# A change to a kernel

A Trainium2 kernel in raw Bass. Each change is traced through the code before it is run; then its result is given, and at the end why.

## The inputs

From the reference program:

~~~python
D_MODEL = 1024
BATCH = 1
SEQ = 512
DEPTH = 1
GRID_W = 64
CTX_LEN = 256
D_MIX = D_MODEL
D_FOURIER = D_MIX // 2
FOURIER_GROUPS = 4
FOURIER_GD = D_FOURIER // FOURIER_GROUPS
D_RG = D_MIX - D_FOURIER
RG_HEADS = 8
RG_HD = D_RG // RG_HEADS
D_IN = D_FOURIER + 2 * D_RG
CONV_W = 4
CONV_PAD_LO = 2
CONV_PAD_HI = CONV_W - 1 - CONV_PAD_LO
RG_C = 8.0
N_EXPERTS = 32
TOP_K = 4
D_FF = D_MODEL
SWIGLU_LIMIT = 7.0
SWIGLU_ALPHA = 1.702
MOE_BLOCK = 256
N_MOD = 6
EPS = 1e-6
kernel_name = 'hybrid_fourier_rglru_moe_dit'
_drawn_inputs = setup_inputs
def setup_inputs(seed: int = 0) -> dict:
    key = jax.random.key(seed)
    ks = jax.random.split(key, 32)
    def nrm(k, shape, scale):
        return jax.random.normal(k, shape, jnp.float32) * scale
    u = jax.random.uniform(ks[14], (DEPTH, 2, D_RG), jnp.float32, 0.9, 0.999)
    a0 = u ** (1.0 / RG_C)
    rg_lam = jnp.log(a0) - jnp.log1p(-a0)
    return {
        'x': nrm(ks[0], (BATCH, SEQ, D_MODEL), 1.0),
        'c': nrm(ks[1], (BATCH, D_MODEL), 1.0),
        'ctx': nrm(ks[2], (BATCH, CTX_LEN, D_MODEL), 1.0),
        'c_ctx': nrm(ks[3], (D_MODEL,), 1.0),
        'w_mod': nrm(ks[4], (DEPTH, D_MODEL, N_MOD * D_MODEL), 0.5 * D_MODEL ** -0.5),
        'b_mod': nrm(ks[5], (DEPTH, N_MOD * D_MODEL), 0.02),
        'g_norm_mix': 1.0 + nrm(ks[6], (DEPTH, D_MODEL), 0.02),
        'g_norm_ffn': 1.0 + nrm(ks[7], (DEPTH, D_MODEL), 0.02),
        'w_in': nrm(ks[8], (DEPTH, D_MODEL, D_IN), D_MODEL ** -0.5),
        'w_fourier': nrm(ks[9], (DEPTH, FOURIER_GROUPS, FOURIER_GD, FOURIER_GD), FOURIER_GD ** -0.5),
        'conv_w': nrm(ks[10], (DEPTH, CONV_W, D_RG), CONV_W ** -0.5),
        'conv_b': nrm(ks[11], (DEPTH, D_RG), 0.02),
        'rg_w_a': nrm(ks[12], (DEPTH, 2, RG_HEADS, RG_HD, RG_HD), RG_HD ** -0.5),
        'rg_b_a': nrm(ks[13], (DEPTH, 2, D_RG), 0.02),
        'rg_w_x': nrm(ks[15], (DEPTH, 2, RG_HEADS, RG_HD, RG_HD), RG_HD ** -0.5),
        'rg_b_x': nrm(ks[16], (DEPTH, 2, D_RG), 0.02),
        'rg_lam': rg_lam,
        'g_out_fourier': 1.0 + nrm(ks[17], (DEPTH, D_FOURIER), 0.02),
        'g_out_rg': 1.0 + nrm(ks[18], (DEPTH, D_RG), 0.02),
        'w_out': nrm(ks[19], (DEPTH, D_MIX, D_MODEL), D_MIX ** -0.5),
        'w_router': nrm(ks[20], (DEPTH, D_MODEL, N_EXPERTS), D_MODEL ** -0.5),
        'b_router': nrm(ks[21], (DEPTH, N_EXPERTS), 0.01),
        'w_gate_up': nrm(ks[22], (DEPTH, N_EXPERTS, D_MODEL, 2 * D_FF), D_MODEL ** -0.5),
        'b_gate_up': nrm(ks[23], (DEPTH, N_EXPERTS, 2 * D_FF), 0.01),
        'w_down': nrm(ks[24], (DEPTH, N_EXPERTS, D_FF, D_MODEL), D_FF ** -0.5),
        'b_down': nrm(ks[25], (DEPTH, N_EXPERTS, D_MODEL), 0.01),
        'g_final': 1.0 + nrm(ks[26], (D_MODEL,), 0.02),
    }
def setup_inputs(seed=0):
    import zlib
    import numpy as np
    out = dict(_drawn_inputs(seed))
    spreads = {}
    factors = {'g_norm_mix': 5.076,
     'g_norm_ffn': 3.339,
     'rg_b_a': 8.0,
     'rg_b_x': 8.0,
     'g_out_fourier': 6.766,
     'g_out_rg': 7.54,
     'b_router': 21.202,
     'b_gate_up': 22.649,
     'b_down': 64.0,
     'g_final': 7.827}
    for name, (base, spread) in spreads.items():
        noise = np.random.default_rng([zlib.crc32(name.encode()), seed]).standard_normal(out[name].shape)
        drawn = base * np.exp(spread * noise) if base else spread * noise
        out[name] = jnp.asarray(drawn.astype(out[name].dtype))
    for name, factor in factors.items():
        out[name] = (out[name] * factor).astype(out[name].dtype)
    return out
~~~

## The kernel

This version passes the check below. Parts that the changes do not touch are left out, as marked.

~~~python
import numpy as np
import concourse.bass as bass
from concourse import mybir
from contextlib import ExitStack
F32 = mybir.dt.float32
F32R = mybir.dt.float32r
BF16 = mybir.dt.bfloat16
I32 = mybir.dt.int32
U32 = mybir.dt.uint32
ALU = mybir.AluOpType
ACT = mybir.ActivationFunctionType
AX = mybir.AxisListType
P = 128
D = 1024
KD = D // P
NL, NC = 512, 256
TL, TC = NL // P, NC // P
DF = 512
DR = 512
GT = DF // P
RT = DR // P
# ... lines 22 to 25 left out
CH = 512
# ... lines 27 to 29 left out
CG = 2
# ... lines 31 to 42 left out
KB = 1024
COLS = {}
# ... lines 45 to 48 left out
    COLS[_name] = (_at, _at + _n)
    _at += _n
NCOL = _at
# ... lines 52 to 88 left out
def build(nc, x, ctx, w_mod, b_mod, w_in, w_fourier, rg_w_a, rg_w_x, w_out, w_router, b_router,
          wgu, bias_rows, wd, g_norm_ffn, g_final, cols, cst, dft, out):
    h_dram = nc.dram_tensor("h_rows", (NL, D), F32, kind="Internal").ap()
    y_dram = nc.dram_tensor("out_parts", (NL * CG, YW), F32, kind="Internal").ap()
    with ExitStack() as stack:
        base = 16512
        RING = base
        SLOT = [RING + 16 * KB * i for i in range(6)]
        ZA = RING + 96 * KB
        ZB = ZA + 24 * KB
        ZD = ZB + 22 * KB
        ZX = ZD + 32 * KB
        SM = ZX + 16 * KB
        SBUF_END = 229344
        def at(name, shape, off, dt=F32):
            return nc.alloc_sbuf_tensor_at(name, shape, dt, offset=off)
# ... lines 105 to 111 left out
        ps = stack.enter_context(nc.psum_tensor("ps", [P, 8, 512], F32))
        def sem(name):
            return stack.enter_context(nc.semaphore(name))
        wm_first = [at("wm_0", [P, 2, 2 * D], ZD), at("wm_1", [P, 2, 2 * D], ZD + 16 * KB),
                    at("wm_2", [P, 2, 2 * D], SLOT[3]), at("wm_3", [P, 2, 2 * D], SLOT[4])]
        wm_rest = [at("wm_a", [P, KD, CH], ZD), at("wm_b", [P, KD, CH], ZD + 16 * KB)]
        x_in = at("x_in", [P, TL, D], ZX)
        c_in = at("c_in", [P, TC, D], ZB)
        xs_c = at("xs_c", [P, TC, D], ZB + 8 * KB)
        junk = at("junk", [P, D], ZB + 16 * KB)
        wf = at("wf", [P, GT, P], ZB + 20 * KB)
        xs_l = at("xs_l", [P, TL, D], SLOT[5])
        win = [at(f"win_{i}", [P, KD, CH], SLOT[(4, 1, 2)[i]]) for i in range(3)]
        hT_l = at("hT_l", [P, KD, NL], ZA)
        hT_c = at("hT_c", [P, KD, NC], ZA + 16 * KB)
        hT_l_hi = at("hT_l_hi", [P, KD, NL], SLOT[0], F32R)
        hT_l_lo = at("hT_l_lo", [P, KD, NL], ZA, F32R)
        hT_c_hi = at("hT_c_hi", [P, KD, NC], SLOT[5], F32R)
        hT_c_lo = at("hT_c_lo", [P, KD, NC], ZA + 16 * KB, F32R)
        win_hi = [at(f"win_hi_{i}", [P, KD, P], SLOT[3] + 4 * KB * i, F32R) for i in range(4)]
        win_lo = [at(f"win_lo_{i}", [P, KD, CH], SLOT[(4, 1, 2)[i]], F32R) for i in range(3)]
        gnf = at("gnf", [P, D], SLOT[5] + 12 * KB)
        bc = at("bc", [P, 4, D], ZX)
        mod_rows = at("mod_rows", [2, 2 * D], ZB)
        fold = [at("f_even", [P, GT, NL // 2], SLOT[5]), at("f_odd", [P, GT, NL // 2], SLOT[5] + 4 * KB)]
# ... lines 137 to 143 stand in the diff
        cv = at("cv", [P, NX - 3], ZB + 6400)
        NB = NC + NL
        xc = at("xc", [P, RT, NB], ZB + 9600)
        gelu = at("gelu", [P, RT, NL], ZA + 16 * KB)
        Am = at("Am", [P, 2, RT, NB], SLOT[0])
        Um = at("Um", [P, 2, RT, NB], SLOT[1] + 8 * KB)
        Rm = at("Rm", [P, RT, NB], SLOT[3])
# ... lines 151 to 160 stand in the diff
        hT2 = [at(f"hT2_{i}", [P, KD, P], SLOT[5] + 4 * KB * i) for i in range(2)]
        junk2 = at("junk2", [P, D], SLOT[5] + 8 * KB)
        RA = ZX
        lg = at("lg", [P, TL, NE], RA)
        ex = at("ex", [P, TL, NE], RA + 512)
        msk = at("msk", [P, TL, NE], RA + 1536)
# ... lines 167 to 175 left out
        lgT = at("lgT", [NE, NL], RA + 5 * KB)
# ... lines 177 to 184 left out
        ring = at("ring", [P, NR, CK, 2, HF], SLOT[0])
        window = [at(f"window_{i}", [P, CK, 2, HF], w) for i, w in enumerate((ZD, ZD + 8 * KB, ZD + 16 * KB, ZD + 24 * KB))]
        xg = at("xg", [P, D], ZB + 16 * KB)
        bias_raw = at("bias_raw", [P, 3 * CH], ZB + 14 * KB)
        bias_w = at("bias_w", [P, 3 * CH], ZB + 8 * KB, F32R)
        gfin = at("gfin", [P, D], ZX + 8 * KB)
        osb = at("osb", [P, YW], ZB + 20 * KB)
# ... lines 192 to 196 left out
        xT = at("xT", [P, KD, M], ZB + 14 * KB)
        y_sb = at("y_sb", [P, TL, D], SLOT[0])
        o_sb = at("o_sb", [P, TL, D], SLOT[2])
        junk3 = at("junk3", [P, D], SLOT[3])
# ... lines 201 to 203 left out
        pc = small("pc", [P, NCOL])
        MM = at("MM", [P, GT, 2, P], SLOT[5] + 12 * KB)
# ... lines 206 to 211 left out
        rsf = small("rsf", [P, 4, TL])
# ... lines 213 to 238 left out
        def col(name):
            a, b = COLS[name]
            return pc[:, a:b]
        def const(name):
            a, b = CST[name]
            return csb[:, a:b]
        ident, ones = const("ident"), const("ones")
        shift_col = sh[:, :, 0:1]
        ffn_gate = bc[:, 3, 0:YW]
        item_no = const("slot")[:, 0:NI]
        wm_v = w_mod.rearrange("(k p) n -> p k n", p=P)
        win_v = w_in.rearrange("(k p) n -> p k n", p=P)
        wo_v = w_out.rearrange("(k p) n -> p k n", p=P)
        rows = lambda a: a.rearrange("(t p) d -> p t d", p=P)
        names = """ld_cols ld_cst ld_wf ld_ctx ld_x ld_wm0 ld_wm1 ld_wm2 ld_wm3 ld_win0 ld_win1 ld_win2 ld_wbd
            ld_zm0 ld_zm1 ld_bc ld_gnf ld_wo0 ld_wo1 ld_wr ld_bias dve_step act_step
            bias_hi csil_ready mod_done mod_copied mod_turned zeroed t_done t_by_act t_by_dve
# ... lines 256 to 263 stand in the diff
            gate_free lg_turned dve_u slot_used moved_a moved_b meta_done at_done xt_done
            bias_used held g_ready act_ready sel_ready idx_ready cur_ready pick_ready s_sig aT_ready
            xT_ready o_copied gathered scattered ssq_out
            rt_out out_ready stored"""
        S = {n: sem(n) for n in names.split()}
        w_ld = [sem(f"w_loaded_{c}") for c in range(NCH)]
        def load_chunk(sp, c, e, p):
            s = bass.ds((p * NCH + c) & (NR - 1), 1)
            src = wgu[e, c, :, :] if c < NGU else wd[e, c - NGU, :, :]
            sp.dma_start(ring[:, s, :, :, :].rearrange("p s k g n -> p (s k g n)"), src).then_inc(w_ld[c], 16)
# ... lines 274 to 276 left out
        ROW_SUMS = (0, 1, 4, 5, 6, 7)
# ... lines 278 to 283 left out
        def pair(i):
            return ps[:, 2 * i:2 * i + 2, :].rearrange("p b n -> p (b n)")
# ... lines 286 to 292 left out
        def fourier_pair(t):
            return pair((2, 3, 1, 2)[t])
# ... lines 295 to 300 left out
        def _(sp):
            def load(dst, src, name, n=16):
                sp.dma_start(dst, src).then_inc(S[name], 16)
            load(pc[:, :], cols, "ld_cols")
            load(csb[:, :], cst, "ld_cst")
            load(c_in[:, :, :], rows(ctx), "ld_ctx")
            load(x_in[:, :, :], rows(x), "ld_x")
            for i in range(4):
                load(wm_first[i][:, :, :], wm_v[:, 2 * i:2 * i + 2, 0:2 * D], f"ld_wm{i}")
            load(win[1][:, :, :], win_v[:, :, CH:2 * CH], "ld_win1")
            load(wf[:, :, :], w_fourier.rearrange("g i j -> i g j"), "ld_wf")
            sp.wait_ge(S["zeroed"], BC_ZERO)
            load(bc[0:1, :, :].rearrange("p a d -> p (a d)"), b_mod[2 * D:6 * D].partition_broadcast(1), "ld_bc")
            for i in range(8):
# ... lines 315 to 318 left out
                load(wm_rest[i % 2][:, :, :], wm_v[:, :, (4 + i) * CH:(5 + i) * CH], f"ld_zm{i % 2}")
                if i == 1:
                    load(win[2][:, :, :], win_v[:, :, 2 * CH:3 * CH], "ld_win2")
                    sp.wait_ge(S["zeroed"], WBD_ZERO)
                    for a, w in enumerate((rg_w_a, rg_w_x)):
                        v = w.rearrange("d (t s) i j -> s i (d t) j", s=2)
                        for h in range(2):
                            load(wbd[64 * h:64 * h + 64, a, :, 64 * h:64 * h + 64], v[h], "ld_wbd")
                if i == 2:
                    sp.wait_ge(S["mod_done"], 4)
                    load(win[0][:, :, :], win_v[:, :, 0:CH], "ld_win0")
                    load(wr[:, :, :], w_router.rearrange("(k p) e -> p k e", p=P), "ld_wr")
                    load(br[0:NE, 0:1], b_router.rearrange("(e o) -> e o", o=1), "ld_wr")
            sp.wait_ge(S["z_ready"], 7)
            load(wo[0][:, :, :], wo_v[:, 0:4, :], "ld_wo0")
            sp.wait_ge(S["f_done"], GT)
            load(dft_sb[:, 0, :, :], dft[0].rearrange("(m p) n -> p m n", p=P), "ld_wf")
            load(dft_sb[:, 1, :, :], dft[1].rearrange("(m p) n -> p m n", p=P), "ld_wf")
            sp.wait_ge(S["y_done"], 4)
# ... lines 338 to 362 stand in the diff
            sp.wait_ge(S["h_stored"], 16 * TL)
            sp.wait_ge(S["gathered"], 16)
            load_chunk(sp, 8, 0, 0)
            load_chunk(sp, 9, 0, 0)
            sp.wait_ge(S["table_ready"], 1)
# ... lines 368 to 370 left out
            def load_expert(i, ahead, ahead_of_last):
                e = sp.value_load(order_i[0:1, bass.ds(i, 1)], min_val=0, max_val=NE - 1)
                for c in range(NCH):
# ... lines 374 to 380 left out
                    load_chunk(sp, c, e, i)
# ... lines 382 to 386 left out
            load(gfin[:, :], g_final.partition_broadcast(P), "ld_gnf")
# ... lines 388 to 396 left out
        def _(pool):
            nc.gpsimd.memset(wbd[:, :, :, :], 0.0).then_inc(S["zeroed"], 1)
            pool.wait_ge(S["ld_cst"], 16)
            nc.gpsimd.tensor_copy(beforeb[:, :], const("before"))
            nc.gpsimd.tensor_copy(onesb[:, :], ones).then_inc(S["bf_ready"], 1)
            pool.wait_ge(S["xs_ready"], TC + TL)
            nc.gpsimd.memset(bc[:, :, :], 0.0).then_inc(S["zeroed"], 1)
            def win_part(j):
                pool.wait_ge(S["win_hi_ready"], j + 1)
                raw, hi, lo = win_tile(j)
                nc.gpsimd.tensor_tensor(lo, raw, hi[:, :, :].bitcast(F32), ALU.subtract).then_inc(S["win_lo_ready"], 1)
# ... lines 408 to 410 left out
            for i in range(2):
                nc.gpsimd.memset(xp[i][:, 0:PAD_LO], 0.0)
                nc.gpsimd.memset(xp[i][:, PAD_LO + NC:PAD_LO + NC + 3], 0.0)
# ... lines 414 to 418 left out
            for k in range(KD):
                pool.wait_ge(S["hc_t"], k + 1)
                last = nc.gpsimd.tensor_tensor(hT_c_lo[:, k, :], hT_c[:, k, :], hT_c_hi[:, k, :].bitcast(F32), ALU.subtract)
# ... lines 422 to 424 left out
            for n in range(2 * RT):
                d, t = n // RT, n % RT
                pool.wait_ge(S["a_ready"], n + 1)
                if n == 0:
                    pool.wait_ge(S["conv_done"], RT)
                if n >= 2:
                    pool.wait_ge(S["w_ready"], n - 1)
# ... lines 432 to 439 stand in the diff
            pool.wait_ge(S["bias_hi"], 1)
            nc.gpsimd.tensor_tensor(bias_w[P // 2:P, :], bias_raw[P // 2:P, :], bias_w[P // 2:P, :].bitcast(F32),
                                    ALU.subtract).then_inc(S["bias_ready"], 1)
            pool.wait_ge(S["bias_ready"], 1)
            nc.gpsimd.memset(xg[:, :], 0.0).then_inc(S["xg_zero"], 1)
            pool.wait_ge(S["xg_zero"], 1)
            pool.wait_ge(S["h_stored"], 16 * TL)
            last_row = pool.to_reg(NL - 1)
            last_part = pool.to_reg(NL * CG - 1)
# ... lines 449 to 453 left out
            pool.wait_ge(S["x2_ready"], TL)
            pool.dma_start(y_dram.rearrange("(t p j) d -> p t (j d)", p=P, j=CG), xl[:, :, :]).then_inc(S["scattered"], 16)
            pool.wait_ge(S["table_ready"], 1)
            n = pool.value_load(n_items[0:1, 0:1], min_val=NE, max_val=NI)
            def scatter(b):
                pool.wait_ge(S["cur_ready"], b + 1)
                pool.wait_ge(S["o_copied"], b + 1)
# ... lines 461 to 470 left out
                        pool.wait_ge(S["xt_done"], b + 1)
                        pool.nop(nofuse=True)
                        gather()
                    with pool.If(b == n):
                        scatter(b)
# ... lines 476 to 481 stand in the diff
            def norm(t0, t1, src, name):
                act.wait_ge(S[name], 16)
                for t in range(t0, t1):
                    if t:
                        act.wait_ge(S["ssq_in"], t)
                    A(junk[:, :], src[:, t - t0, :], ACT.Square, accum_out=ss[:, t:t + 1]).then_inc(S["ssq_in"], 1)
                act.wait_ge(S["ssq_in"], t1)
                A(ss[:, t0:t1], ss[:, t0:t1], ACT.Sqrt, bias=const("eps"), scale=1.0 / D).then_inc(S["root_in"], 1)
            act.wait_ge(S["ld_cst"], 16)
            norm(0, TC, c_in, "ld_ctx")
            norm(TC, TC + TL, x_in, "ld_x")
            def evac_T(u):
                act.wait_ge(S["t_done"], u + 1)
                A(T_unit(u), ps[:, u % 4, :], ACT.Copy).then_inc(S["t_by_act"], 1)
            for u in range(0, TU, 2):
                evac_T(u)
            def win_part(j):
# ... lines 499 to 504 left out
                raw, hi, lo = win_tile(j)
                A(hi[:, :, :], raw, ACT.Copy).then_inc(S["win_hi_ready"], 1)
# ... lines 507 to 511 left out
            for k in range(KD):
                A(hT_l_hi[:, k, :], hT_l[:, k, :], ACT.Identity, bias=sh[:, k, 0:1], scale=sc[:, k, 0:1]).then_inc(S["hl_by_act"], 1)
            for k in range(KD):
                A(hT_c_hi[:, k, :], hT_c[:, k, :], ACT.Identity, bias=sh[:, k, 1:2], scale=sc[:, k, 1:2]).then_inc(S["hc_hi"], 1)
            act.wait_ge(S["zeroed"], EDGES_ZERO)
            for t in range(RT):
# ... lines 518 to 520 left out
                A(xp[t % 2][:, PAD_LO:PAD_LO + NC], ps[:, t % 2, 0:NC], ACT.Copy)
                A(xp[t % 2][:, NC + 5:NC + 5 + NL], ps[:, 2 + t % 2, :], ACT.Copy).then_inc(S["xr_copied"], 1)
                win_part(4 + t)
            for t in range(RT):
                act.wait_ge(S["gr_done"], t + 1)
                win_part(8 + t)
                A(gelu[:, t, :], ps[:, 4 + t, :], ACT.Gelu_apprx_tanh).then_inc(S["gelu_done"], 1)
            act.wait_ge(S["sp_ready"], 1)
            A(sp_t[:, 2, :], sp_t[:, 1, :], ACT.Exp, scale=-1.0).then_inc(S["sp_ready"], 1)
            for g in range(GT):
                act.wait_ge(S["f_done"], g + 1)
                A(upper[:, g, :], ps[:, 4 + g, NL // 2:], ACT.Copy).then_inc(S["f_upper"], 1)
            for d in range(2):
                for t in range(RT):
                    n = 2 * (RT * d + t)
                    act.wait_ge(S["gate_mm"], n + 1)
                    if d == 1 and t == 0:
                        act.wait_ge(S["root_ready"], RT)
                        act.wait_ge(S["ix_ready"], 2 * RT)
                    A(Rm[:, t, :], pair(n % 2)[:, NC:NC + NB], ACT.Sigmoid,
                      bias=pc[:, COLS["b_a"][0] + RT * d + t:COLS["b_a"][0] + RT * d + t + 1]).then_inc(S["sig_done"], 1)
                    act.wait_ge(S["gate_mm"], n + 2)
                    A(Um[:, d, t, :], pair((n + 1) % 2)[:, NC:NC + NB], ACT.Sigmoid,
                      bias=pc[:, COLS["b_x"][0] + RT * d + t:COLS["b_x"][0] + RT * d + t + 1]).then_inc(S["sig_done"], 1)
                if d == 0:
                    act.wait_ge(S["sp_ready"], 3)
                for t in range(RT):
                    m = RT * d + t
                    act.wait_ge(S["sig_done"], 2 * m + 1)
                    A(Am[:, d, t, :], Rm[:, t, :], ACT.Exp, scale=nsp[:, 0, m:m + 1]).then_inc(S["a_ready"], 1)
                for t in range(RT):
                    m = RT * d + t
                    act.wait_ge(S["a_ready"], m + 1)
                    A(Rm[:, t, :], Rm[:, t, :], ACT.Tanh, scale=nsp[:, 1, m:m + 1]).then_inc(S["th_ready"], 1)
                if d == 1:
# ... lines 556 to 593 stand in the diff
                    act.wait_ge(S["ssq_ffn"], t)
                A(junk2[:, :], xl[:, t, :], ACT.Square, accum_out=ss[:, t:t + 1]).then_inc(S["ssq_ffn"], 1)
            def root_x2(t):
                act.wait_ge(S["ssq_ffn"], t + 1)
                A(rsf[:, 3, t:t + 1], ss[:, t:t + 1], ACT.Sqrt, bias=const("eps"), scale=1.0 / D).then_inc(S["rt_ffn"], 1)
            def copy_hT2(t):
# ... lines 600 to 602 left out
                A(hT2[t % 2][:, :, :].rearrange("p k n -> p (k n)"), pair(2 + t % 2), ACT.Copy).then_inc(S["ht_copied"], 1)
# ... lines 604 to 608 left out
            A(sh[:, :, 0], ps[:, 1, 256:256 + KD], ACT.Copy)
# ... lines 610 to 615 left out
            for t in range(TL):
                last = A(ex[:, t, :], lg[:, t, :], ACT.Exp, bias=rs8[:, t:t + 1])
            last.then_inc(S["ex_ready"], 1)
            for c in range(NW):
                act.wait_ge(w_ld[c], 16)
                A(window[c][:, :, :, :], ring_chunk(c, 0), ACT.Copy).then_inc(S["moved_a"], 1)
            def copy_aT(h, b):
                act.wait_ge(S["at_done"], 2 * b + 1 + h)
                A(aT[:, h, :, :].rearrange("p i n -> p (i n)"), ps[:, 3, h * GW:(h + 1) * GW], ACT.Copy).then_inc(S["aT_ready"], 1)
            def sigmoid(h, b):
                act.wait_ge(S["g_ready"], 2 * b + 1 + h)
                A(sg[:, :], gb[:, :], ACT.Sigmoid, scale=ALPHA).then_inc(S["s_sig"], 1)
            def move(c, p, b):
# ... lines 629 to 631 left out
                A(window[c % NW][:, :, :, :], ring_chunk(c, p), ACT.Copy).then_inc(S["moved_b"], 1)
            act.wait_ge(S["table_ready"], 1)
            n = act.value_load(n_items[0:1, 0:1], min_val=NE, max_val=NI)
            with act.Fori(0, NI) as b:
                with act.If(b < n):
                    p = act.value_load(item_p[0:1, bass.ds(b, 1)], min_val=0, max_val=NE - 1)
                    A(table_kept[:, :], ones[:, 0:1], ACT.Sigmoid)
# ... lines 639 to 646 left out
            def square_out(t):
# ... lines 648 to 650 left out
                A(junk3[:, :], y_sb[:, t, :], ACT.Square, accum_out=ss[:, t:t + 1]).then_inc(S["ssq_out"], 1)
            def root_out(t):
                act.wait_ge(S["ssq_out"], t + 1)
                A(rsf[:, 1, t:t + 1], ss[:, t:t + 1], ACT.Sqrt, bias=const("eps"), scale=1.0 / D).then_inc(S["rt_out"], 1)
# ... lines 655 to 658 left out
        def _(dve):
            V = nc.vector
            steps = [0]
            def link(ins):
                steps[0] += 1
                ins.then_inc(S["dve_step"], 1)
                dve.wait_ge(S["dve_step"], steps[0])
# ... lines 666 to 671 left out
            V.tensor_tensor(sp_t[:, 1, :], sp_t[:, 0, :], col("lam"), ALU.max).then_inc(S["sp_ready"], 1)
# ... lines 673 to 685 left out
            for q in range(4):
                V.tensor_copy(mod_rows[:, q * CH:(q + 1) * CH], ps[32 * q:32 * q + 2, 6, :]).then_inc(S["mod_copied"], 1)
# ... lines 688 to 697 left out
            for k in range(KD):
# ... lines 699 to 701 left out
                V.tensor_tensor(hT_l_lo[:, k, :], hT_l[:, k, :], hT_l_hi[:, k, :].bitcast(F32), ALU.subtract).then_inc(S["hl_by_dve"], 1)
# ... lines 703 to 732 left out
            dve.wait_ge(S["sp_ready"], 2)
# ... lines 734 to 745 left out
            V.tensor_scalar(nsp[:, 1, :], q_, RG_C, None, ALU.mult).then_inc(S["sp_ready"], 1)
# ... lines 747 to 767 left out
            def ix(d):
                for t in range(RT):
                    dve.wait_ge(S["sig_done"], 2 * (RT * d + t) + 2)
                    V.tensor_tensor(Um[:, d, t, :], Um[:, d, t, :], xc[:, t, :], ALU.mult).then_inc(S["ix_ready"], 1)
            def weigh(d):
                for t in range(RT):
                    m = RT * d + t
                    dve.wait_ge(S["q_ready"], m + 1)
                    dve.wait_ge(S["th_ready"], m + 1)
                    V.scalar_tensor_tensor(Rm[:, t, :], Qm[m % 2][:, :], 1.0, Rm[:, t, :], ALU.add, ALU.mult).then_inc(S["w_ready"], 1)
            def drive(d):
                for t in range(RT):
                    m = RT * d + t
                    dve.wait_ge(S["root_ready"], m + 1)
                    V.tensor_tensor(Um[:, d, t, :], Um[:, d, t, :], Rm[:, t, :], ALU.mult).then_inc(S["ix_ready"], 1)
            def scan(d):
                for t in range(RT):
                    a, u = Am[:, d, t, :], Um[:, d, t, :]
                    if t == 0:
                        dve.wait_ge(S["ix_ready"], 2 * RT * (d + 1))
                        if d == 1:
                            dve.wait_ge(S["a_ready"], 2 * RT)
                    if d == 0:
                        link(V.tensor_tensor_scan(u[:, 0:NC], a[:, 0:NC], u[:, 0:NC], 0.0, ALU.mult, ALU.add))
                        link(V.tensor_tensor_scan(u[:, NC:], a[:, NC:], u[:, NC:], u[:, NC - 1:NC], ALU.mult, ALU.add))
                    else:
                        link(V.tensor_tensor_scan(u[:, 0:NC][:, ::-1], a[:, 0:NC][:, ::-1], u[:, 0:NC][:, ::-1], 0.0, ALU.mult, ALU.add))
                        link(V.tensor_tensor_scan(u[:, NC:][:, ::-1], a[:, NC:][:, ::-1], u[:, NC:][:, ::-1], u[:, 0:1], ALU.mult, ALU.add))
            f_fold(0, 3)
            f_fold(3, 4)
            ix(0)
            for i in range(4):
                y_copy(i)
            weigh(0)
            drive(0)
# ... lines 803 to 829 stand in the diff
            dve.wait_ge(S["ld_x"], 32)
# ... lines 831 to 839 stand in the diff
                dve.wait_ge(S["pr_read"], t + 1)
                V.tensor_tensor(xl[:, t, :], xl[:, t, :], Fb[:, t, :], ALU.add).then_inc(S["x2_ready"], 1)
            def ffn_norm(t):
                dve.wait_ge(S["rt_ffn"], t + 1)
                link(V.reciprocal(rsf[:, 3, t:t + 1], rsf[:, 3, t:t + 1]))
                V.scalar_tensor_tensor(h_sb[:, t, :], xl[:, t, :], rsf[:, 3, t:t + 1], bc[:, 2, :], ALU.mult, ALU.mult).then_inc(S["h_ready"], 1)
# ... lines 846 to 850 left out
            dve.wait_ge(S["rsf_ready"], 2)
# ... lines 852 to 862 left out
            V.tensor_copy(bc[M:P, 3, 0:YW], bc[M:P, 3, YW:D])
            def pick_slots(b, e):
                return V.scalar_tensor_tensor(sel[:, :, :], const("slot").unsqueeze(1).to_broadcast([P, TL, P]),
# ... lines 866 to 872 left out
            def pick_expert(b):
                V.tensor_scalar(pick[:, :].rearrange("p (j m) -> p j m", j=CG), const("expert_of_row").unsqueeze(2).to_broadcast([P, CG, M]),
# ... lines 875 to 880 left out
            def hold_numbers(v):
                V.scalar_tensor_tensor(idx_h[:, :], idx_n[:, :], float(CG), const("part"), ALU.mult, ALU.add)
# ... lines 883 to 950 left out
            V.memset(osb[:, :], 0.0).then_inc(S["o_copied"], 1)
# ... lines 952 to 967 left out
            V.tensor_scalar(table[:, 3 * NI + NE:3 * NI + 2 * NE], const("expert")[0:NE, :], place[:, 3:4], blocks[:, 0:1], ALU.is_gt, ALU.mult).then_inc(S["ended_ready"], 1)
# ... lines 969 to 1005 left out
            with dve.Fori(0, NI) as b:
                with dve.If(b < n):
# ... lines 1008 to 1011 left out
                        dve.wait_ge(S["slot_used"], NCH * b + c - NW + 1)
                        move(c, p)
                    def first_of_next(c):
                        dve.wait_ge(S["slot_used"], NCH * b + NCH + c - NW + 1)
                        move(c, p_next)
# ... lines 1017 to 1022 stand in the diff
                    swiglu(0, b)
                    second(8)
                    second(9)
                    swiglu(1, b)
                    dve.wait_ge(S["scattered"], 16 * b + 32)
                    V.tensor_copy(idx_c[:, :], idx_h[:, :]).then_inc(S["cur_ready"], 1)
                    dve.wait_ge(S["bias_used"], b + 1)
# ... lines 1030 to 1035 left out
                    V.scalar_tensor_tensor(osb[:, :], ps[:, 2, :], gate_h[:, 0:1], ffn_gate, ALU.mult, ALU.mult).then_inc(S["o_copied"], 1)
                    first_of_next(3)
            dve.wait_ge(S["ld_gnf"], 32)
            def scaled(t):
                dve.wait_ge(S["rt_out"], t + 1)
                link(V.reciprocal(rsf[:, 1, t:t + 1], rsf[:, 1, t:t + 1]))
                V.scalar_tensor_tensor(o_sb[:, t, :], y_sb[:, t, :], rsf[:, 1, t:t + 1], gfin[:, :], ALU.mult, ALU.mult).then_inc(S["out_ready"], 1)
# ... lines 1043 to 1045 left out
        def _(pe):
            MMUL = nc.tensor.matmul
# ... lines 1048 to 1082 left out
            def project(j, bank, h_hi, h_lo, n, waits=False):
                raw, hi, lo = win_tile(j)
# ... lines 1085 to 1092 left out
            def latents(j, bank, waits=False):
                return project(j, bank, hT_l_hi, hT_l_lo, NL, waits)
# ... lines 1095 to 1107 left out
            for g in range(GT):
                pe.wait_ge(S["gelu_done"], g + 1)
                latents(8 + g, 4 + g).then_inc(S["f_done"], 1)
            def gates(d):
                for t in range(RT):
                    for a in range(2):
# ... lines 1114 to 1118 left out
                        if n >= 2:
                            pe.wait_ge(S["sig_done"], n - 1)
                        if n == 2 * RT:
                            pe.wait_ge(S["y_copied"], 4)
                        v = pair(n % 2)
                        MMUL(v[:, NC:2 * NC], wbd[:, a, RT * d + t, :], xc[:, t, 0:NC], start=True, stop=True)
                        MMUL(v[:, 2 * NC:], wbd[:, a, RT * d + t, :], xc[:, t, NC:], start=True, stop=True).then_inc(S["gate_mm"], 1)
            def z_sum(j, i):
                if j >= 2:
                    pe.wait_ge(S["bc_ready"], j - 1)
                pe.wait_ge(S["z_ready"], i + 1)
                MMUL(ps[:, 2 + i % 2, :], ones, bc[:, i // 2, (i % 2) * CH:(i % 2 + 1) * CH], start=True, stop=True).then_inc(S["z_done"], 1)
            gates(0)
            pe.wait_ge(S["f_copied"], 2)
            pe.wait_ge(S["sig_done"], 2 * RT)
            for s in range(2):
                for m in range(TL // 2):
                    for g in range(GT):
                        last = MMUL(ps[:, 4 + 2 * s + m, g * P:(g + 1) * P], fold[s][:, g, m * P:(m + 1) * P], MM[:, g, s, :],
                                    start=True, stop=True)
                        if s and m == 0:
                            last = MMUL(ps[0:1, 2, g * P:(g + 1) * P], upper[:, g, 0:1], MM[:, g, 0, :], start=True, stop=True)
                    last.then_inc(S["y_done"], 1)
            pe.wait_ge(S["y_copied"], 4)
            pe.wait_ge(S["ld_wf"], 48)
            for g in range(GT):
                for s in range(2):
                    for m in range(TL // 2):
                        last = MMUL(ps[:, 4 + g, :], Y[:, s, m, g * P:(g + 1) * P], dft_sb[:, s, m, :],
                                    start=(m == 0 and s == 0), stop=(m == 1 and s == 1))
# ... lines 1149 to 1158 stand in the diff
                    for g in range(GT):
                        last = MMUL(ps[:, 0, TL * i + t:TL * i + t + 1], sq(g, t), ones[:, 0:1], start=(g == 0), stop=(g == GT - 1))
# ... lines 1161 to 1188 stand in the diff
            project_fourier(2)
            pe.wait_ge(S["pf_copied"], 1)
# ... lines 1191 to 1197 stand in the diff
                if t >= 3:
                    pe.wait_ge(S["pr_read"], t - 2)
                project_recurrent(t)
            def turn_h(t):
                pe.wait_ge(S["h_ready"], t + 1)
                if t < 2:
# ... lines 1204 to 1206 left out
                for k in range(KD):
                    last = nc.tensor.transpose(pair(2 + t % 2)[:, k * P:(k + 1) * P], h_sb[:, t, k * P:(k + 1) * P], ident)
                    if k % 4 == 3:
                        last.then_inc(S["ht_done"], 1)
            def route(t):
                pe.wait_ge(S["ht_copied"], t + 1)
                for k in range(KD):
                    last = MMUL(ps[0:NE, lg_bank(t), t * P:(t + 1) * P], wr[:, k, :], hT2[t % 2][:, k, :], start=(k == 0), stop=(k == KD - 1))
                last.then_inc(S["lg_done"], 1)
            def shift_columns():
                pe.wait_ge(S["z_ready"], 4)
                for k in range(KD):
                    MMUL(ps[:, 1, 256 + k:257 + k], bc[:, 1, k * P:(k + 1) * P], ones[:, 0:1], start=True, stop=True)
            def route_shift():
                for k in range(KD):
                    MMUL(ps[0:NE, 0, 3 * P:3 * P + 1], wr[:, k, :], shift_col[:, k, :], start=(k == 0), stop=(k == KD - 1))
# ... lines 1223 to 1260 left out
            MMUL(ps[0:NE, 6, 0:NE], ones[0:NE, 0:NE], later[:, :], start=True, stop=True).then_inc(S["place_turned"], 1)
            pe.wait_ge(S["blocks_ready"], 1)
            MMUL(ps[0:NE, 4, 0:1], later[:, :], blocks[:, :], start=True, stop=True).then_inc(S["begin_done"], 1)
# ... lines 1264 to 1270 left out
            MMUL(ps[:, 5, 0:3 * NI + 2 * NE + 1], ones[0:NE, :], table[:, :], start=True, stop=True).then_inc(S["items_done"], 1)
# ... lines 1272 to 1274 left out
            def bias(bank):
                return MMUL(ps[:, bank, :], pick[:, :], bias_w[:, bank * CH:(bank + 1) * CH], start=True, stop=False)
            def gate_up(h, k0, k1, b):
                for k in range(k0, k1):
# ... lines 1279 to 1281 left out
                    for j in range(CG):
                        last = MMUL(ps[M * j:M * (j + 1), h, :].rearrange("m (g n) -> m g n", g=2), xT[:, k, :],
# ... lines 1284 to 1286 left out
            def down(h, k0, k1, b):
                for k in range(k0, k1):
# ... lines 1289 to 1292 left out
                    for y in range(CG):
                        last = MMUL(ps[M * y:M * (y + 1), 2, :], aT[:, h, i, M * j:M * (j + 1)],
# ... lines 1295 to 1305 left out
            n = pe.value_load(n_items[0:1, 0:1], min_val=NE, max_val=NI)
            with pe.Fori(0, NI) as b:
                with pe.If(b < n):
                    pe.wait_ge(S["gate_free"], b + 1)
                    slots_meta(b + 2)
# ... lines 1311 to 1321 stand in the diff
                    down(0, 0, 4, b)
                    act_to_channels(1, b)
                    rows_to_channels(16 * b + 32)
                    pe.wait_ge(S["aT_ready"], 2 * b + 2)
                    down(1, 0, 4, b)
_PERM = serpentine_order()
def expert_biases(b_gate_up, b_down):
    gu = np.asarray(b_gate_up)[0].reshape(NE, 2, 2, CG, GW).transpose(3, 0, 2, 1, 4).reshape(CG, NE, 2 * CH)
    dn = np.asarray(b_down)[0].reshape(NE, CG, YW).transpose(1, 0, 2)
    rows = np.concatenate([gu, dn], axis=2).reshape(CG * NE, 3 * CH)
    return np.ascontiguousarray(np.concatenate([rows, rows]))
# ... lines 1333 to 1335 left out
def down_chunks(w):
    v = np.asarray(w)[0].reshape(NE, NCH - NGU, CK, P, D)
    return np.ascontiguousarray(v.transpose(0, 1, 3, 2, 4)).reshape(NE, NCH - NGU, P, CK * D)
def kernel(x, c, ctx, c_ctx, w_mod, b_mod, g_norm_mix, g_norm_ffn, w_in, w_fourier, conv_w,
# ... lines 1340 to 1346 left out
    cols = {"c": tiles(c), "c_ctx": tiles(c_ctx), "g_mix": tiles(g_norm_mix), "b_shift": tiles(bm[:D]),
            "b_scale": tiles(bm[D:2 * D]), "conv_w": tiles(conv_w), "conv_b": tiles(conv_b), "b_a": tiles(rg_b_a),
            "b_x": tiles(rg_b_x), "lam": tiles(rg_lam), "g_f": tiles(g_out_fourier), "g_r": tiles(g_out_rg)}
    cst, dft = constants()
    arrays = {
# ... lines 1352 to 1356 left out
        "cols": a(np.concatenate([cols[k] for k in COLS], axis=1)), "cst": cst, "dft": dft,
# ... lines 1358 to 1361 left out
    out = nc.dram_tensor("out_rows", (NL, D), F32, kind="ExternalOutput").ap()
    build(nc, *args, out)
    r = run_bass_kernel_spmd(nc, [{f"in_{k}": v for k, v in arrays.items()}], core_ids=[0])
    got = np.empty((1, NL, D), np.float32)
    got[0, _PERM] = r.results[0]["out_rows"]
    return got
~~~

## The check

Each version is built for the chip and then run in the instruction-level simulator with its race detector on. The run must end, and the outputs must be finite and agree with the reference within bounds. A version can fail by a data race, a semaphore race, a deadlock, NaN or inf, wrong values, a read of memory that it has not written, or a refusal by the build. The simulator fills memory that was never written with NaN and refuses most reads of bytes that still belong to an earlier tile. The race detector takes semaphore waits and drains, with what follows from them, as order. Queue order serves between TensorE's matmuls and transposes, except in the row-tile case below; on another engine it does not order a compute instruction's write after an earlier compute instruction's read, whatever the distance. It also counts as data races, when nothing orders them, two engines on one PSUM bank and 32-partition quadrant, reads included; two matmuls from different row tiles of one tiling mode into one bank and quadrant; and two Pool instructions in which different Q7 cores both read or both write the same 16 partitions, the cores being counted from each operand's start partition. A wait on an engine's compute instruction covers its earlier compute instructions. Most reads of SBUF or PSUM bytes last written under another tensor's name are refused, padding included.

## Change 1, to the kernel above

~~~diff
--- before.py
+++ after.py
@@ -137,7 +137,7 @@
         upper = at("f_upper", [P, GT, NL // 2], SLOT[5] + 8 * KB)
         dft_sb = at("dft_sb", [P, 2, TL // 2, NL], SLOT[4])
         Y = at("Y", [P, 2, TL // 2, DF], ZA)
-        catF = [at("catF_hi", [P, GT, NL], SLOT[5], F32R), at("catF_lo", [P, GT, NL], ZB, F32R)]
+        catF = at("catF", [P, GT, NL], SLOT[5])
         NX = PAD_LO + NC + 1 + PAD_LO + NL + 1
         LAT0 = NC + 3
         xp = [at(f"xp_{i}", [P, NX], ZB + 3200 * i) for i in range(2)]
@@ -151,10 +151,9 @@
         Qm = [at(f"Qm_{i}", [P, NB], ZB + 3200 * i) for i in range(2)]
         sqF = at("sqF", [P, GT, NL], ZB + 9600)
         wo = [at("wo_f", [P, GT, D], ZD), at("wo_r", [P, RT, D], ZD + 16 * KB)]
-        wo_f_hi = at("wo_f_hi", [P, 2, GT, CH], ZA, F32R)
-        wo_f_lo = at("wo_f_lo", [P, GT, D], ZD, F32R)
-        catR = at("catR", [P, RT, NL], ZA + 16 * KB)
-        x_raw = at("x_raw", [P, TL, D], SLOT[3])
+        wo_r_hi = at("wo_r_hi", [P, 2, RT, CH], SLOT[0], F32R)
+        wo_r_lo = at("wo_r_lo", [P, RT, D], ZD + 16 * KB, F32R)
+        catR = [at("catR_hi", [P, RT, NL], ZA + 16 * KB, F32R), at("catR_lo", [P, 2, RT, NB], SLOT[1] + 8 * KB, F32R)]
         xl = at("xl", [P, TL, D], ZA)
         Fb = at("Fb", [P, TL, D], SLOT[4])
         h_sb = at("h_sb", [P, TL, D], SLOT[4])
@@ -256,8 +255,8 @@
             root_in film_ready bf_ready ssq_in xs_ready hl_by_act hl_by_dve
             hc_hi hc_t hc_lo hl_t win_hi_ready win_lo_ready mm_done mm_copied xr_done xr_copied conv_done
             gr_done gelu_done f_done f_upper f_copied gate_mm sig_done z_ready z_done bc_ready y_done y_copied
-            dft_done cf_copied ssf_done sp_ready ix_ready a_ready th_ready q_ready w_ready root_ready
-            rg_ready sqr_ready ssr_done root_heads rsf_ready cf_lo catR_ready
+            dft_done sqF_ready cf_copied ssf_done sp_ready ix_ready a_ready th_ready q_ready w_ready root_ready
+            rg_ready sqr_ready ssr_done root_heads rsf_ready catR_hi_ready catR_lo_ready
             wo_hi_ready wo_lo_ready pf_done pf_copied pr_done pr_read x2_ready ssq_ffn rt_ffn lg_copied
             h_ready h_stored blocks_ready place_ready place_turned begin_done ended_ready items_done ht_done ht_copied lg_done
             tok_picked tok_done m8_ready ex_ready mask_ready pos_done table_ready xg_zero bias_ready
@@ -338,25 +337,25 @@
             load(gnf[:, :], g_norm_ffn.partition_broadcast(P), "ld_gnf")
             sp.wait_ge(S["z_ready"], 8)
             load(wo[1][:, :, :], wo_v[:, 4:8, :], "ld_wo1")
-            sp.wait_ge(S["ix_ready"], 4 * RT)
-            load(x_raw[:, :, :], rows(x), "ld_x")
+            sp.wait_ge(S["dft_done"], GT)
+            load(xl[:, :, :], rows(x), "ld_x")
             sp.wait_ge(S["ssf_done"], 1)
             load(bias_raw[:, :], bias_rows, "ld_bias")
             def store_h(t):
                 sp.wait_ge(S["h_ready"], t + 1)
                 sp.dma_start(h_dram[t * P:(t + 1) * P, :], h_sb[:, t, :]).then_inc(S["h_stored"], 16)
-            sp.wait_ge(S["ssr_done"], 1)
+            sp.wait_ge(S["pf_done"], TL)
+            load_chunk(sp, 6, 0, 0)
+            load_chunk(sp, 7, 0, 0)
+            store_h(0)
+            store_h(1)
+            sp.wait_ge(S["pr_done"], TL)
             for c in range(4):
                 load_chunk(sp, c, 0, 0)
-            store_h(0)
-            store_h(1)
+            store_h(2)
+            store_h(3)
             load_chunk(sp, 4, 0, 0)
             load_chunk(sp, 5, 0, 0)
-            sp.wait_ge(S["x2_ready"], 2)
-            load_chunk(sp, 6, 0, 0)
-            load_chunk(sp, 7, 0, 0)
-            store_h(2)
-            store_h(3)
             sp.wait_ge(S["lg_done"], TL)
             load_chunk(sp, 10, 0, 0)
             load_chunk(sp, 11, 0, 0)
@@ -432,8 +431,8 @@
                 nc.gpsimd.tensor_tensor(Qm[n % 2][:, :], Am[:, d, t, :], Am[:, d, t, :], ALU.mult).then_inc(S["q_ready"], 1)
             def wo_part(n):
                 pool.wait_ge(S["wo_hi_ready"], n + 1)
-                nc.gpsimd.tensor_tensor(wo_f_lo[:, :, n * CH:(n + 1) * CH], wo[0][:, :, n * CH:(n + 1) * CH],
-                                        wo_f_hi[:, n, :, :].bitcast(F32), ALU.subtract).then_inc(S["wo_lo_ready"], 1)
+                nc.gpsimd.tensor_tensor(wo_r_lo[:, :, n * CH:(n + 1) * CH], wo[1][:, :, n * CH:(n + 1) * CH],
+                                        wo_r_hi[:, n, :, :].bitcast(F32), ALU.subtract).then_inc(S["wo_lo_ready"], 1)
             wo_part(0)
             wo_part(1)
             pool.wait_ge(S["wo_lo_ready"], 2)
@@ -476,6 +475,17 @@
         @block.scalar
         def _(act):
             A = nc.scalar.activation
+            def copy_sums(j0, j1):
+                for j in range(j0, j1):
+                    i = ROW_SUMS[j]
+                    act.wait_ge(S["z_done"], j + 1)
+                    A(bc[:, i // 2, (i % 2) * CH:(i % 2 + 1) * CH], ps[:, 2 + i % 2, :], ACT.Copy).then_inc(S["bc_ready"], 1)
+            def root_heads(i):
+                act.wait_ge(S[("ssf_done", "ssr_done")[i]], 1)
+                A(rsf[:, 2 + i, :], ps[:, 0, TL * i:TL * (i + 1)], ACT.Sqrt, bias=const("eps"), scale=1.0 / DF).then_inc(S["root_heads"], 1)
+            def copy_fourier(t):
+                act.wait_ge(S["pf_done"], t + 1)
+                A(Fb[:, t, :], fourier_pair(t), ACT.Copy, scale=rsf[:, 0, t:t + 1]).then_inc(S["pf_copied"], 1)
             act.wait_ge(S["ld_cols"], 16)
             a0 = COLS["c"][0]
             A(sp_t[:, 0:2, :].rearrange("p a b -> p (a b)"), pc[:, a0:a0 + 2 * KD], ACT.Sigmoid).then_inc(S["act_step"], 1)
@@ -556,38 +566,29 @@
                     act.wait_ge(S["ix_ready"], 3 * RT)
                     for g in range(GT):
                         act.wait_ge(S["dft_done"], g + 1)
-                        A(sqF[:, g, :], ps[:, 4 + g, :], ACT.Square)
-                        A(catF[0][:, g, :], ps[:, 4 + g, :], ACT.Copy, scale=pc[:, COLS["g_f"][0] + g:COLS["g_f"][0] + g + 1]).then_inc(S["cf_copied"], 1)
+                        A(sqF[:, g, :], ps[:, 4 + g, :], ACT.Square).then_inc(S["sqF_ready"], 1)
+                    for g in range(GT):
+                        A(catF[:, g, :], ps[:, 4 + g, :], ACT.Copy, scale=pc[:, COLS["g_f"][0] + g:COLS["g_f"][0] + g + 1]).then_inc(S["cf_copied"], 1)
+                    copy_sums(0, 2)
                 for t in range(RT):
                     m = RT * d + t
                     act.wait_ge(S["w_ready"], m + 1)
                     A(Rm[:, t, :], Rm[:, t, :], ACT.Sqrt).then_inc(S["root_ready"], 1)
-            def copy_sums(j0, j1):
-                for j in range(j0, j1):
-                    i = ROW_SUMS[j]
-                    act.wait_ge(S["z_done"], j + 1)
-                    A(bc[:, i // 2, (i % 2) * CH:(i % 2 + 1) * CH], ps[:, 2 + i % 2, :], ACT.Copy).then_inc(S["bc_ready"], 1)
-            def root_heads(i):
-                act.wait_ge(S[("ssf_done", "ssr_done")[i]], 1)
-                A(rsf[:, 2 + i, :], ps[:, 0, TL * i:TL * (i + 1)], ACT.Sqrt, bias=const("eps"), scale=1.0 / DF).then_inc(S["root_heads"], 1)
-            def copy_fourier(t):
-                act.wait_ge(S["pf_done"], t + 1)
-                A(Fb[:, t, :], fourier_pair(t), ACT.Copy, scale=rsf[:, 0, t:t + 1]).then_inc(S["pf_copied"], 1)
-            copy_sums(0, 4)
             root_heads(0)
-            copy_sums(4, 6)
+            copy_sums(2, len(ROW_SUMS))
             act.wait_ge(S["rsf_ready"], 1)
             copy_fourier(0)
             copy_fourier(1)
             for t in range(RT):
                 act.wait_ge(S["rg_ready"], t + 1)
                 A(Um[:, 1, t, NC:], Um[:, 0, t, NC:], ACT.Square).then_inc(S["sqr_ready"], 1)
-                A(catR[:, t, :], Um[:, 0, t, NC:], ACT.Copy, scale=pc[:, COLS["g_r"][0] + t:COLS["g_r"][0] + t + 1]).then_inc(S["catR_ready"], 1)
+                A(catR[0][:, t, :], Um[:, 0, t, NC:], ACT.Copy, scale=pc[:, COLS["g_r"][0] + t:COLS["g_r"][0] + t + 1]).then_inc(S["catR_hi_ready"], 1)
             copy_fourier(2)
             copy_fourier(3)
             act.wait_ge(S["ld_bias"], 16)
             A(bias_w[:, :], bias_raw[:, :], ACT.Copy).then_inc(S["bias_hi"], 1)
             root_heads(1)
+            act.wait_ge(S["rsf_ready"], 2)
             def square_x2(t):
                 act.wait_ge(S["x2_ready"], t + 1)
                 if t:
@@ -803,27 +804,23 @@
             scan(0)
             z_chunk(7)
             ix(1)
-            def round_wo():
-                dve.wait_ge(S["ld_wo0"], 16)
-                dve.wait_ge(S["dft_done"], GT)
-                for n in range(2):
-                    V.tensor_copy(wo_f_hi[:, n, :, :], wo[0][:, :, n * CH:(n + 1) * CH]).then_inc(S["wo_hi_ready"], 1)
-            round_wo()
             weigh(1)
-            dve.wait_ge(S["w_ready"], 2 * RT)
-            for g in range(GT):
-                dve.wait_ge(S["cf_copied"], g + 1)
-                V.scalar_tensor_tensor(catF[1][:, g, :], ps[:, 4 + g, :], pc[:, COLS["g_f"][0] + g:COLS["g_f"][0] + g + 1],
-                                       catF[0][:, g, :].bitcast(F32), ALU.mult, ALU.subtract).then_inc(S["cf_lo"], 1)
+            dve.wait_ge(S["ld_wo1"], 16)
+            for n in range(2):
+                V.tensor_copy(wo_r_hi[:, n, :, :], wo[1][:, :, n * CH:(n + 1) * CH]).then_inc(S["wo_hi_ready"], 1)
             drive(1)
             scan(1)
-            for t in range(RT):
-                link(V.tensor_tensor(Um[:, 0, t, NC:], Um[:, 0, t, NC:], Um[:, 1, t, NC:], ALU.add))
-                V.tensor_tensor(Um[:, 0, t, NC:], Um[:, 0, t, NC:], gelu[:, t, :], ALU.mult).then_inc(S["rg_ready"], 1)
             def rstd_heads(i):
                 dve.wait_ge(S["root_heads"], i + 1)
                 V.reciprocal(rsf[:, i, :], rsf[:, 2 + i, :]).then_inc(S["rsf_ready"], 1)
             rstd_heads(0)
+            for t in range(RT):
+                link(V.tensor_tensor(Um[:, 0, t, NC:], Um[:, 0, t, NC:], Um[:, 1, t, NC:], ALU.add))
+                V.tensor_tensor(Um[:, 0, t, NC:], Um[:, 0, t, NC:], gelu[:, t, :], ALU.mult).then_inc(S["rg_ready"], 1)
+            for t in range(RT):
+                dve.wait_ge(S["catR_hi_ready"], t + 1)
+                V.scalar_tensor_tensor(catR[1][:, 0, t, NC:], Um[:, 0, t, NC:], pc[:, COLS["g_r"][0] + t:COLS["g_r"][0] + t + 1],
+                                       catR[0][:, t, :].bitcast(F32), ALU.mult, ALU.subtract).then_inc(S["catR_lo_ready"], 1)
             dve.wait_ge(S["bc_ready"], len(ROW_SUMS))
             dve.wait_ge(S["ld_gnf"], 16)
             link(V.scalar_tensor_tensor(bc[:, 2, :], bc[:, 2, :], 1.0, gnf[:, :], ALU.add, ALU.mult))
@@ -831,9 +828,7 @@
             def gated_fourier(t):
                 dve.wait_ge(S["pf_copied"], t + 1)
                 link(V.tensor_tensor(Fb[:, t, :], Fb[:, t, :], bc[:, 0, :], ALU.mult))
-                if t == 0:
-                    dve.wait_ge(S["pf_done"], TL)
-                link(V.tensor_tensor(xl[:, t, :], x_raw[:, t, :], Fb[:, t, :], ALU.add))
+                link(V.tensor_tensor(xl[:, t, :], xl[:, t, :], Fb[:, t, :], ALU.add))
             def residual(t):
                 dve.wait_ge(S["pr_done"], t + 1)
                 V.scalar_tensor_tensor(Fb[:, t, :], pair(1 + t % 3), rsf[:, 1, t:t + 1], bc[:, 0, :], ALU.mult, ALU.mult).then_inc(S["pr_read"], 1)
@@ -1017,6 +1012,7 @@
                     second(4)
                     second(5)
                     dve.wait_ge(S["gathered"], 16 * b + 16)
+                    dve.wait_ge(S["o_copied"], b + 1)
                     hold_numbers(b + 1)
                     numbers(b + 2)
                     pick_tokens(b + 2, e)
@@ -1149,10 +1145,10 @@
                 last.then_inc(S["dft_done"], 1)
                 if g == 1:
                     gates(1)
+            pe.wait_ge(S["sig_done"], 4 * RT)
             def sum_rows(j0, j1):
                 for j in range(j0, j1):
                     z_sum(j, ROW_SUMS[j])
-            pe.wait_ge(S["sig_done"], 4 * RT)
             sum_rows(0, 2)
             def square_sums(i, sq, name):
                 for t in range(TL):
@@ -1161,28 +1157,32 @@
                 last.then_inc(S[name], 1)
             def project_fourier(t):
                 for n in range(2):
-                    out = fourier_pair(t)[:, n * CH:(n + 1) * CH]
+                    for k in range(GT):
+                        last = MMUL(fourier_pair(t)[:, n * CH:(n + 1) * CH], catF[:, k, t * P:(t + 1) * P], wo[0][:, k, n * CH:(n + 1) * CH],
+                                    start=(k == 0), stop=(k == GT - 1))
+                last.then_inc(S["pf_done"], 1)
+            def project_recurrent(t):
+                out = pair(1 + t % 3)
+                for n in range(2):
                     if t == 0:
                         pe.wait_ge(S["wo_lo_ready"], n + 1)
-                    for k in range(GT):
-                        hi, lo = [c[:, k, t * P:(t + 1) * P] for c in catF]
-                        w_h, w_l = wo_f_hi[:, n, k, :], wo_f_lo[:, k, n * CH:(n + 1) * CH]
-                        MMUL(out, hi, w_h, start=(k == 0), stop=False)
-                        MMUL(out, hi, w_l, start=False, stop=False)
-                        last = MMUL(out, lo, w_h, start=False, stop=(k == GT - 1))
-                last.then_inc(S["pf_done"], 1)
-            def project_recurrent(t):
+                    for k in range(RT):
+                        hi = catR[0][:, k, t * P:(t + 1) * P]
+                        MMUL(out[:, n * CH:(n + 1) * CH], hi, wo_r_hi[:, n, k, :], start=(k == 0), stop=False)
+                        MMUL(out[:, n * CH:(n + 1) * CH], hi, wo_r_lo[:, k, n * CH:(n + 1) * CH], start=False, stop=False)
                 for n in range(2):
                     for k in range(RT):
                         if t == 0 and n == 0:
-                            pe.wait_ge(S["catR_ready"], k + 1)
-                        last = MMUL(pair(1 + t % 3)[:, n * CH:(n + 1) * CH], catR[:, k, t * P:(t + 1) * P], wo[1][:, k, n * CH:(n + 1) * CH],
-                                    start=(k == 0), stop=(k == RT - 1))
+                            pe.wait_ge(S["catR_lo_ready"], k + 1)
+                        last = MMUL(out[:, n * CH:(n + 1) * CH], catR[1][:, 0, k, NC + t * P:NC + (t + 1) * P], wo_r_hi[:, n, k, :],
+                                    start=False, stop=(k == RT - 1))
                 last.then_inc(S["pr_done"], 1)
-            pe.wait_ge(S["cf_lo"], GT)
+            pe.wait_ge(S["sqF_ready"], GT)
+            square_sums(0, lambda g, t: sqF[:, g, t * P:(t + 1) * P], "ssf_done")
+            pe.wait_ge(S["cf_copied"], GT)
+            pe.wait_ge(S["ld_wo0"], 16)
             project_fourier(0)
             sum_rows(2, 4)
-            square_sums(0, lambda g, t: sqF[:, g, t * P:(t + 1) * P], "ssf_done")
             project_fourier(1)
             sum_rows(4, 6)
             pe.wait_ge(S["bc_ready"], len(ROW_SUMS))
@@ -1191,7 +1191,7 @@
             project_fourier(3)
             pe.wait_ge(S["sqr_ready"], RT)
             square_sums(1, lambda g, t: Um[:, 1, g, NC + t * P:NC + (t + 1) * P], "ssr_done")
-            pe.wait_ge(S["ld_wo1"], 16)
+            pe.wait_ge(S["catR_hi_ready"], RT)
             pe.wait_ge(S["ld_wr"], 32)
             for t in range(TL):
                 pe.wait_ge(S["pf_copied"], (3, TL, 2)[t] if t < 3 else TL)
@@ -1311,11 +1311,11 @@
                     pe.wait_ge(S["pick_ready"], b + 1)
                     bias(0)
                     bias(1)
-                    pe.wait_ge(S["o_copied"], b + 1)
-                    bias(2).then_inc(S["bias_used"], 1)
                     pe.wait_ge(S["xT_ready"], b + 1)
                     gate_up(0, 0, 8, b)
                     gate_up(1, 0, 4, b)
+                    pe.wait_ge(S["o_copied"], b + 1)
+                    bias(2).then_inc(S["bias_used"], 1)
                     act_to_channels(0, b)
                     gate_up(1, 4, 8, b)
                     pe.wait_ge(S["aT_ready"], 2 * b + 1)
~~~

### Trace

1. The diff, in order.
- `catF` becomes one F32 tensor, 8 KB at `SLOT[5]`; `catF_lo` at `ZB` goes.
- `wo_f_hi` and `wo_f_lo` go. `wo_r_hi` arrives at `SLOT[0]`, `wo_r_lo` at `ZD + 16 * KB`, `catR_hi` at `ZA + 16 * KB`, `catR_lo` at `SLOT[1] + 8 * KB`. `x_raw` goes.
- Semaphores: `sqF_ready`, `catR_hi_ready`, `catR_lo_ready` in; `cf_lo`, `catR_ready` out.
- Sync: x goes to `xl` after `dft_done`; chunk loads and `store_h` are reordered.
- Pool: `wo_part` subtracts on `wo[1]`.
- Scalar: helpers move up, squares precede the `catF` copies, `copy_sums(0, 2)` moves inside d == 1, `catR[0]` is F32R, and a wait on `rsf_ready` 2 is added.
- Vector: rounding of `wo[1]` goes between `weigh(1)` and `drive(1)`; `catR[1]` is formed; `rstd_heads(0)` moves; `gated_fourier` works on `xl`; an `o_copied` wait joins the item loop.
- Tensor: Fourier projection is plain, the recurrent one is split three ways, square sums move earlier, `bias(2)` moves later.

2. `catF`, bytes 0 to 8192 of `SLOT[5]`, overlays `fold`. Does a fold read remain? Scalar waits `dft_done` up to 4, and those matmuls follow the fold matmuls whose results they need through `y_copied`. `upper` starts at 8 KB and `MM` at 12 KB, so the 8 KB tensor touches neither. Closed.

3. The `xl` load covers `ZA` 0 to 16 KB. `Y` is 2·2·512·4 = 8192 bytes there, and its last reader is the dft matmul that raises `dft_done` to 4, which the load waits for. `gelu` begins at `ZA + 16 * KB`, just past it. The older `hT_l_lo` reads precede `f_done`, which also precedes. Vector waits `ld_x` 32 before the first addition. Closed.

4. Does the early `copy_sums(0, 2)` block Scalar for ever? It needs `z_done` 2. Tensor needs `sig_done` 16, already issued by Scalar before this block, and `z_ready` 2, from Vector chunks ahead of `z_chunk(7)`. Banks 2 and 3 are released by the same `sig_done` 16. `ix_ready` 12 is 4 from `ix(0)`, 4 from `drive(0)` and 4 from `ix(1)`, none of which needs the moved copies. No cycle.

5. Does `dve.wait_ge(S["ld_wo1"], 16)` deadlock? Sync needs `y_done` 4 and `z_ready` 8, and Vector issued `z_chunk(7)` before `ix(1)`. The load can finish. Closed by that order.

6. `wo_r_hi` is `[P, 2, RT, CH]`: 2·4·512·4 = 16384 bytes per partition from `SLOT[0]`. Half n = 0 fills 0 to 8192 and n = 1 fills 8192 to 16384. The same slot holds `Am = at("Am", [P, 2, RT, NB], SLOT[0])`, with NB = 256 + 512 = 768. One row is 3072 bytes and one direction is 12288 bytes. The rows are therefore:
- `Am[:, 0, 0..3]`: 0 to 12288.
- `Am[:, 1, 0]`: 12288 to 15360.
- `Am[:, 1, 1]`: 15360 to 18432.
- `Am[:, 1, 2..3]`: 18432 to 24576.
Hence the n = 1 copy covers all of `Am[:, 1, 0]` and the first 1024 bytes of `Am[:, 1, 1]`.

7. Are those rows dead by then? Vector's order is `ix(1)`, `weigh(1)`, the two copies into `wo_r_hi`, `drive(1)`, `scan(1)`. In `scan(1)` at t = 0, `a, u = Am[:, d, t, :], Um[:, d, t, :]` gives `Am[:, 1, 0, :]`, and the first scan reads `a[:, 0:NC][:, ::-1]`, bytes 12288 to 13312. The second reads 13312 to 15360. At t = 1 the first scan reads 15360 to 16384, also overwritten. Only t = 2 and 3 are untouched.

8. Could `Am[:, 1, ...]` be written after the copies, which would restore them? Its only printed writer is Scalar's `A(Am[:, d, t, :], Rm[:, t, :], ACT.Exp, ...)`. `weigh(1)` waits `th_ready` 8, and each Tanh follows `a_ready` and the Exp loop on Scalar. All four Exps are complete before the rounding. The lost coefficients never return.

9. Is the failure a race before it is a bad read? Pool's reads of `Am` for `Qm` end before `q_ready` 8, which `weigh(1)` waits for. Scans of direction 0 went through `link`. Scalar's Exp writes are covered by `th_ready` 8. The overwrite is therefore ordered after every earlier access. Next, `scan(1)` waits `ix_ready` 16, whose last four increments come from `drive(1)` on Vector, after the copies; that wait covers them as earlier instructions. The reads are ordered too. What remains is an ordered read, under the name `Am`, of bytes last written under `wo_r_hi`. The check refuses that.

10. Remaining alias: `catR_lo` has the shape and offset of `Um`, so `catR[1][:, 0, t, NC:]` is written in place over `Um[:, 0, t, NC:]`. Scalar's square and copy of it come before `catR_hi_ready` t + 1, which Vector waits for. The square sums read `Um[:, 1, ...]`, not the replaced half. Closed.

11. `catR_hi` replaces `gelu` at the same 8 KB. Scalar writes row t after `rg_ready` t + 1, the increment on the multiply that reads `gelu[:, t, :]`. Closed. `wo_r_lo` is in place over `wo[1]`: Pool waits `wo_hi_ready`, so Vector's read of the half has ended, and Tensor waits `wo_lo_ready` in `project_recurrent(0)`.

12. Fourier side: `square_sums` writes bank 0 after `sig_done` 16, and `project_fourier(0)` writes banks 4 and 5 after `cf_copied` 4, by which the squares and copies of the dft banks are done. `bias_raw` lands at `ZB + 14 * KB` over the end of `sqF`, after `ssf_done`. Closed.

13. Chunk loads 6 and 7 reach `SLOT[3]`, where `Rm` lay. They wait `pf_done` 4. The last Fourier projection comes after `pf_copied` 1, hence `rsf_ready` 1, hence after `scan(1)` and `drive(1)`. `store_h(0)` waits `h_ready` 1, which needs only `pr_done` 1, so nothing later on Sync blocks it. In the item loop `bias(2)` still precedes the `down` calls and waits `o_copied` b + 1. Vector's added wait for the same value needs Vector's own previous item only.

14. Forecast: the changes of type, semaphores and order hold up where printed, but the 16 KB `wo_r_hi` runs 4 KB into the backward direction's `Am` while `scan(1)` has yet to read it. This is certain on every schedule, and comes before the recurrent projection. The first scan of `scan(1)`, t = 0, should be refused as a read of another tensor's bytes; without that refusal, the backward recurrence would use weights as decay factors and give wrong values.

Verdict before the run: it reads memory that it has not written, or goes out of bounds (chance of passing: 3 in 100).

### Result

The version read memory that it had not written, or went out of bounds.

~~~text
RuntimeError: Attempt to read data for sbuf tensor Am_91 (id: 48) accessed memory that's potentially conflicting with
  - wo_r_hi_99 (line 104, 
~~~

## Trying a fix

Steps 6 to 9 found this. Am_91 (id 48) is the tensor being read; wo_r_hi_99, with line 104, the allocation helper, is the conflicting one, and the message is cut there. The two rounding copies must follow the last linked scan.

~~~diff
--- before.py
+++ after.py
@@ -806,9 +806,9 @@
             ix(1)
             weigh(1)
+            drive(1)
+            scan(1)
             dve.wait_ge(S["ld_wo1"], 16)
             for n in range(2):
                 V.tensor_copy(wo_r_hi[:, n, :, :], wo[1][:, :, n * CH:(n + 1) * CH]).then_inc(S["wo_hi_ready"], 1)
-            drive(1)
-            scan(1)
             def rstd_heads(i):
                 dve.wait_ge(S["root_heads"], i + 1)
~~~

Every scan passes through `link`, so all reads of `Am` end before `wo_r_hi` is written, and the ring chunks reach `SLOT[0]` only after `pr_done` 4. Pool's `wo_part` and the first recurrent projection merely wait longer; nothing that `drive(1)` or `scan(1)` needs depends on `wo_hi_ready`, so no cycle appears. The in-place `catR_lo`, the new Scalar wait on `rsf_ready` 2 and left-out lines could still hide a second fault. Chance of passing: 87 in 100.

The patched version passed the check.

The run confirms that the patch cures the fault in the simulator; it was not run on a chip. "The two rounding copies must follow the last linked scan" is too strong: the `n = 0` half overlays `Am[:, 0]` alone, and the `n = 1` half needs both scans of `t == 0` and the first scan of `t == 1`. The early rounding is given up. Scans do not close all `Am` reads: Pool's end at `q_ready`.

## Why change 1 failed

The rule that decides comes from the check: most reads of bytes last written under another tensor's name are refused. Before the change no rounded weights lay in `SLOT[0]`: `wo_f_hi` stood at `ZA`, written after `dft_done`, and the first printed ring loads over `Am` waited for `ssr_done`, which lies behind `scan(1)`.

A chip would be harmed too (not run): by the code, rounded `w_out` values would stand as decay factors in the backward recurrence of tiles 0 and 1.

The trace in hindsight. The forecast was right. Steps 6 to 8 decided it: the byte map, the order before `scan(1)`, and the absence of a later write to `Am`. Step 9 rightly made it an ordered bad read and not a race.

Step 13 is false in "`h_ready` 1, which needs only `pr_done` 1". Scalar's `act.wait_ge(S["rsf_ready"], 2)` stands before `square_x2`, so `h_ready` also needs `root_heads` 2. (`ssr_done`, which that rests on, already comes before `pr_done` 1 in Tensor's order.) This chain waits on no later Sync load in the printed lines.

Step 5 rested partly on left-out lines for `z_ready`. The patched version keeps the changed buffers and semaphores, and its pass shows in the simulator that the aliases and waits of steps 2 to 4 and 10 to 13 do no harm together. It moves the `ld_wo1` wait behind `scan(1)`, so it does not test step 5's placement; the failing run does, since by the printed lines the refused read of `Am` lies beyond that wait. The trace named no second fault, and none showed.

To carry over. When a new tensor is placed by byte offset over a buffer still in use, add up both extents and find the last reader that still needs the old contents of the overlapped bytes; unless that reader is itself the instruction that writes them in place, the first write to those bytes through the new tensor must come after that reader has completed, not merely after the last writer.
